# A change to a kernel

A Trainium2 kernel in raw Bass. Each change is traced through the code before it is run; then its result is given, and at the end why.

## The inputs

From the reference program:

~~~python
D_MODEL = 1024
BATCH = 1
SEQ = 256
DEPTH = 1
RET_HEADS = 4
RET_QK_DIM = 128
RET_V_DIM = 256
RET_CHUNK = 128
RET_QK_W = RET_HEADS * RET_QK_DIM
RET_V_W = RET_HEADS * RET_V_DIM
NA_HEADS = 8
NA_HEAD_DIM = 64
NA_W = NA_HEADS * NA_HEAD_DIM
GRID_W = 64
NA_WIN_ROWS = 8
NA_WIN_COLS = 16
NA_Q_BLOCK_COLS = 16
NA_K_BLOCK_COLS = 32
NA_REL_ROWS = 2 * NA_WIN_ROWS - 1
NA_REL_COLS = 2 * NA_WIN_COLS - 1
D_FF = 2816
RMS_EPS = 1e-6
ROPE_BASE = 10000.0
NEG_INF = -1e30
MIX_SPLITS = (RET_QK_W, RET_QK_W, RET_V_W, RET_V_W, NA_W, NA_W, NA_W, D_MODEL, D_MODEL)
MIX_IN_W = sum(MIX_SPLITS)
DEPTH_2 = 2
N_MIXERS = 2
N_MOBA_LAYERS = (DEPTH_2 + 1) // 2
N_DIFF_LAYERS = DEPTH_2 // 2
MOBA_HEAD_DIM = 64
MOBA_HEADS = D_MODEL // MOBA_HEAD_DIM
MOBA_BLOCK = 256
MOBA_TOPK = 3
MOBA_Q_CHUNK = 16
DIFF_HEAD_DIM = 64
DIFF_HEADS = D_MODEL // (2 * DIFF_HEAD_DIM)
DIFF_Q_BLOCK = 128
D_FF_2 = 4 * D_MODEL
ROPE_THETA = 500000.0
MOBA_ROT = MOBA_HEAD_DIM // 4
LN_EPS = 1e-5
def setup_inputs(seed=0):
    out = dict(first_inputs(seed))
    for name, value in second_inputs(seed + 1).items():
        if name != "x":
            out[name + "_2"] = value
    return out
def setup_inputs(seed=0):
    import zlib
    import numpy as np
    out = dict(_drawn_inputs(seed))
    spreads = {}
    factors = {'na_rel_bias': 8.0,
     'ffn2_post_norm': 3.357,
     'diff_lam_q1_2': 5.783,
     'diff_lam_k1_2': 4.168,
     'diff_lam_k2_2': 3.695,
     'diff_subln_g_2': 8.0}
    for name, (base, spread) in spreads.items():
        noise = np.random.default_rng([zlib.crc32(name.encode()), seed]).standard_normal(out[name].shape)
        drawn = base * np.exp(spread * noise) if base else spread * noise
        out[name] = __import__('jax').numpy.asarray(drawn.astype(out[name].dtype))
    for name, factor in factors.items():
        out[name] = (out[name] * factor).astype(out[name].dtype)
    return out
~~~

## The kernel

This version passes the check below. Parts that the changes do not touch are left out, as marked.

~~~python
from contextlib import ExitStack
import math
import numpy as np
import concourse.bass as bass
from concourse import mybir
ALU = mybir.AluOpType
ACT = mybir.ActivationFunctionType
AX = mybir.AxisListType
F32 = mybir.dt.float32
F32R = mybir.dt.float32r
U32 = mybir.dt.uint32
I32 = mybir.dt.int32
# ... lines 13 to 15 left out
D = 1024
KD = D // P
BANK = 512
D_FF = 2816
FF_B = 256
# ... lines 21 to 27 left out
UNIT = 2048
RING = 6
# ... lines 30 to 32 left out
NA_H, NA_D = 8, 64
# ... lines 34 to 36 left out
REL_USED = 2 * GRID_R - 1
# ... lines 38 to 70 left out
LATE = (S_MLP1, S_MLP2)
# ... lines 72 to 115 left out
class Steps:
    def __init__(self, sem):
        self.sem, self.n = sem, 0
    def inc(self, ins):
        ins.then_inc(self.sem, 1)
        self.n += 1
    def wait(self, eng):
        eng.wait_ge(self.sem, self.n)
def two_blocks_kernel(nc, d, out):
    with ExitStack() as ctx:
        def sb(name, shape, dt=F32):
            return ctx.enter_context(nc.sbuf_tensor(name, shape, dt))
        def sem(name):
            return ctx.enter_context(nc.semaphore(name))
# ... lines 130 to 132 left out
        w_raw = sb("w_raw", [P, RING, UNIT])
        lo_w = at("lo_w", [P, RING, UNIT], w_base)
        hi_w = sb("hi_w", [P, RING, UNIT], F32R)
# ... lines 136 to 182 left out
        ps = ctx.enter_context(nc.psum_tensor("ps", [P, 8 * BANK], F32))
        def bank(b, n=1):
# ... lines 185 to 190 left out
        zt = part(2048, NT * D, NT)
# ... lines 192 to 219 left out
        rel = area[0:REL_USED * NA_H, 11264 - P:11264]
        mod_rows = piece_acc[0:96, 0, 0:P]
        row_a, row_g, row_b = (aux[:, i * D:(i + 1) * D] for i in range(3))
# ... lines 223 to 235 left out
        w_landed = [sem(f"w_landed{i}") for i in range(RING)]
        w_hi, w_lo, w_used = sem("w_hi"), sem("w_lo"), sem("w_used")
# ... lines 238 to 241 left out
        part_done = sem("part_done")
        sq_done = sem("sq_done")
        shift_done = sem("shift_done")
        x_quarter, z_quarter = sem("x_quarter"), sem("z_quarter")
        xT_done, xT_out, xT_lo_done = sem("xT_done"), sem("xT_out"), sem("xT_lo_done")
# ... lines 247 to 252 stand in the diff
        ch_act, ch_lo = sem("ch_act"), sem("ch_lo")
        x_new = sem("x_new")
# ... lines 255 to 257 left out
        mod_landed = [sem("mod_landed0"), sem("mod_landed1")]
        mod_step = sem("mod_step")
        piece_done, mod_sums = sem("piece_done"), sem("mod_sums")
# ... lines 261 to 267 stand in the diff
        vecT, vec_out, c_done = sem("vecT"), sem("vec_out"), sem("c_done")
        small_exp, small_in = sem("small_exp"), sem("small_in")
        exponent_done, decay_done = sem("exponent_done"), sem("decay_done")
        ret_s, ret_p, ret_y, ret_sq, ret_out = (sem("ret_" + n) for n in ("scores", "probs", "sums", "squares", "out"))
        gate_rg, gated, half_merged, merged = sem("gate_rg"), sem("gated"), sem("half_merged"), sem("merged")
        rel_zero, rel_in, rel_out, bias_in = (sem(n) for n in ("rel_zero", "rel_in", "rel_out", "bias_in"))
# ... lines 274 to 285 left out
        def wait_part(eng, s, t, n):
            if (t, n) == (1, 1):
                eng.wait_ge(w_used, LAST_UNIT[s] + 1)
            elif (t, n) == (1, 0) and s in BY_UNIT:
                eng.wait_ge(w_used, LAST_UNIT[s])
            else:
                eng.wait_ge(part_done, PARTS_BEFORE[s] + 2 * t + n + 1)
        def out_part(s, t, n):
            return bank(OUT_BANK[s] + 2 * t + n)
        def tile(t):
            return slice(t * P, (t + 1) * P)
        def half_cols(h):
            return slice(h * BANK, (h + 1) * BANK)
        def last_cols(i):
            return slice(BANK + i * BANK // 2, BANK + (i + 1) * BANK // 2)
        @block.sync
        def _(sp):
            def slot_free(u):
                if u >= RING:
                    sp.wait_ge(w_used, u + 1 - RING)
            def unit(u, src, k):
                slot_free(u)
                dst = w_raw[:, ring_slot(u), :].rearrange("p (k n) -> p k n", k=k)
                sp.dma_start(dst, src).then_inc(w_landed[ring_slot(u)], 32)
            def swiglu_in(u, w, i, half):
                slot_free(u)
                dst = w_raw[:, ring_slot(u), :].rearrange("p (k g f) -> p k g f", k=4, g=2)
                for g in range(2):
                    src = w[:, 4 * half:4 * half + 4, g, i * FF_B:(i + 1) * FF_B]
                    sp.dma_start(dst[:, :, g, :], src).then_inc(w_landed[ring_slot(u)], 16)
            def swiglu(u0, w_in, w_out):
                w_in = w_in.rearrange("(k p) (g f) -> p k g f", p=P, g=2)
                w_out = w_out.rearrange("(b k p) n -> p b k n", p=P, k=2)
                def out_unit(u, i):
                    slot_free(u)
                    dst = w_raw[:, ring_slot(u), :].rearrange("p (k n) -> p k n", k=2)
                    src = w_out[:, i:i + 1, :, :].rearrange("p b k n -> p (b k) n")
                    sp.dma_start(dst, src).then_inc(w_landed[ring_slot(u)], 32)
# ... lines 324 to 364 left out
            def qkv_out(u0, w_in, w_out):
                w_in = w_in.rearrange("(k p) n -> p k n", p=P)
                w_out = w_out.rearrange("(k p) n -> p k n", p=P)
                for b, (name, j) in enumerate(QKV_BLOCKS):
                    for half in range(2):
# ... lines 370 to 387 stand in the diff
            w_mix = d["w_mix_in"][0].rearrange("(k p) n -> p k n", p=P)
            for b, (name, j) in enumerate(MIX_BLOCKS):
                for half in range(2):
# ... lines 391 to 407 left out
            for t in range(NT):
                for h in range(2):
                    if (t, h) == (1, 1):
                        continue
                    if (t, h) == (0, 1):
                        sp.wait_ge(side_fin, 1)
                    else:
                        sp.wait_ge(x_fin, max(2 * t + h, 1))
                    sp.dma_start(out[0, tile(t), half_cols(h)], x[:, t, half_cols(h)]).then_inc(stored, 16)
            for i in range(2):
                cols = last_cols(i)
                sp.wait_ge(x_fin, 3 + i)
                sp.dma_start(out[0, tile(1), cols], x[:, 1, cols]).then_inc(stored, 16)
            sp.wait_ge(stored, 16 * (NT * 2 + 1))
        @block.tensor
        def _(pe):
# ... lines 424 to 429 left out
            def in_unit(u, lhs, c0, banks, first, last, ch=None, part=False, tiles=range(NT), middle=None):
                low_ready(u)
                rhi = hi_w[:, ring_slot(u), :].rearrange("p (k n) -> p k n", k=4)
                rlo = lo_w[:, ring_slot(u), :].rearrange("p (k n) -> p k n", k=4)
                for t in tiles:
# ... lines 435 to 442 left out
                    if t == NT - 1:
                        mm.then_inc(w_used, 1)
                    elif part:
                        mm.then_inc(part_done, 1)
            def down_part(u, h, c0, t, n, first, last):
                rhi = hi_w[:, ring_slot(u), :].rearrange("p (k n) -> p k n", k=2)
                rlo = lo_w[:, ring_slot(u), :].rearrange("p (k n) -> p k n", k=2)
                for k in range(2):
                    mm = three(bank(2 * t + n), h[0][:, h[2] + c0 + k, tile(t)], h[1][:, h[2] + c0 + k, tile(t)],
                               rhi[:, k, half_cols(n)], rlo[:, k, half_cols(n)], first and k == 0, last and k == 1)
                return mm
            def down_unit(u, h, c0, first):
# ... lines 455 to 458 left out
                mm.then_inc(w_used, 1)
            def down_tail(s, units, last_T, src, lo_done=hidT_lo):
# ... lines 461 to 470 left out
                for (u, h, c0, b), n in order:
# ... lines 472 to 474 left out
                    if u == units[-1][0]:
                        mm.then_inc(part_done, 1)
                for u, h, c0, b in units:
                    mm = down_part(u, h, c0, 1, 0, False, u == units[-1][0])
                mm.then_inc(part_done, 1)
                for i, (u, h, c0, b) in enumerate(units):
                    down_part(u, h, c0, 1, 1, False, u == units[-1][0]).then_inc(w_used, 1)
# ... lines 482 to 485 left out
            def x_quarter_T(b, t, h, src):
                if b == 0:
                    pe.wait_ge(ld_x[t][h], 16)
                elif b - 1 in RMS_STAGES:
                    pe.wait_ge(x_quarter, quarter(b - 1, t, h))
                else:
                    pe.wait_ge(z_quarter, quarter(b - 1 - S_MOBA, t, h))
                for c in range(4):
                    off = first_chunk(c) if (b, t, h) == (0, 0, 0) else quarter_bank(b, t, h) * BANK + c * P
                    mm = pe.transpose(ps[:, off:off + P], src[:, t, (4 * h + c) * P:(4 * h + c + 1) * P], ident[:, :])
                mm.then_inc(xT_done, 1)
            def entry_unit(u, b, t, block, half, between=None):
# ... lines 498 to 511 left out
                if t == NT - 1:
                    mm.then_inc(w_used, 1)
            def late_T(b, pair):
                if pair == 0:
                    pe.wait_ge(z_half, LATE.index(b) + 1)
                else:
                    pe.wait_ge(z_quarter, quarter(b - 1 - S_MOBA, 0, 0))
                for c in (2 * pair, 2 * pair + 1):
                    off = chunk_bank(b, 0, 0, c) * BANK + c * P
                    mm = pe.transpose(ps[:, off:off + P], zt[:, 0, c * P:(c + 1) * P], ident[:, :])
                mm.then_inc(xT_done if pair else xT_half, 1)
            def opening_parts(u):
                return [w[:, ring_slot(u), :].rearrange("p (k n) -> p k n", k=4) for w in (hi_w, lo_w)]
# ... lines 525 to 531 left out
            def first_unit():
                pe.wait_ge(first_x, 1)
                pe.wait_ge(first_hi, 1)
                by_high(0, 0, 0)
                x_quarter_T(0, 1, 0, x)
                pe.wait_ge(first_hi, 2)
                by_high(0, 0, 1)
                pe.wait_ge(first_lo, 1)
# ... lines 540 to 542 left out
                pe.wait_ge(first_hi, 3)
                by_high(0, 0, 2)
                pe.wait_ge(w_hi, 1)
                by_high(0, 0, 3)
                x_quarter_T(0, 0, 1, x)
# ... lines 548 to 550 left out
                x_quarter_T(0, 1, 1, x)
# ... lines 552 to 560 left out
                mm.then_inc(w_used, 1)
            def second_unit():
                for t in range(NT):
                    pe.wait_ge(xT_lo_done, entry_quarter(0, t, 1))
                    for k in range(4):
                        if t == 0 and k < 2:
                            pe.wait_ge(first_hi, 4 + k)
                        if t == 0 and k == 2:
                            pe.wait_ge(w_hi, 2)
                        by_high(1, t, k)
                pe.wait_ge(first_lo, 2)
# ... lines 572 to 576 left out
                mm.then_inc(w_used, 1)
            def entry(u0, b, src):
                def second_tile_T():
                    x_quarter_T(b, 1, 0, src)
                    x_quarter_T(b, 1, 1, src)
                first_three = [(u0, 0, 0), (u0 + 1, 0, 1), (u0 + 2, 1, 0)]
                for u, block, half in first_three:
                    entry_unit(u, b, 0, block, half, second_tile_T if src is zt and block == 1 else None)
# ... lines 585 to 588 left out
            def late_entry(u0, b):
                n = LATE.index(b)
                def weights(u):
                    return [w[:, ring_slot(u), :].rearrange("p (k n) -> p k n", k=4) for w in (hi_w, lo_w)]
                def x_high(u, block, half, t, ks, parts=(0, 1)):
                    for k in ks:
                        for part in parts:
                            mm = pe.matmul(bank(4 + 2 * block + t), xT_hi[:, 4 * half + k, tile(t)], weights(u)[part][:, k, :],
                                           start=half == 0 and k == 0 and part == 0, stop=False)
                    return mm
                def x_low(u, block, half, t, ks):
                    for k in ks:
                        mm = pe.matmul(bank(4 + 2 * block + t), xT_lo[:, 4 * half + k, tile(t)], weights(u)[0][:, k, :],
                                       start=False, stop=half == 1 and k == 3)
                    return mm
# ... lines 604 to 614 stand in the diff
                x_high(u0 + 2, 1, 0, 0, (2, 3), (0,))
                pe.wait_ge(xT_lo_done, quarter(b, 0, 0))
                x_low(u0, 0, 0, 0, (2, 3))
# ... lines 618 to 629 stand in the diff
                x_high(u0, 0, 0, 1, range(4))
                pe.wait_ge(xT_lo_done, quarter(b, 1, 0))
                x_low(u0, 0, 0, 1, range(4)).then_inc(w_used, 1)
                pe.wait_ge(xT_lo_done, quarter(b, 1, 1))
                x_high(u0 + 1, 0, 1, 1, range(4))
                x_low(u0 + 1, 0, 1, 1, range(4)).then_inc(w_used, 1)
                x_high(u0 + 2, 1, 0, 1, range(4))
                x_low(u0 + 2, 1, 0, 1, range(4)).then_inc(w_used, 1)
# ... lines 638 to 691 left out
            def mlp(s, u0, b0, t0):
                def up_turned(j):
# ... lines 694 to 699 left out
                    whi = hi_w[:, ring_slot(u), :].rearrange("p (k f) -> p k f", k=KD)
                    wlo = lo_w[:, ring_slot(u), :].rearrange("p (k f) -> p k f", k=KD)
                    for f in range(2):
                        dst, cols = bank(pair + f), slice(f * P, (f + 1) * P)
# ... lines 704 to 710 left out
                    mm.then_inc(w_used, 1)
# ... lines 712 to 731 left out
                down_tail(s, [(u0 + turned_down(j), turned_hT[j % 4], 0, t0 + j) for j in range(N_TURN - 3, N_TURN)],
                          lambda: None, None if s == S_MLP2 else zt, turned_lo_done)
# ... lines 734 to 738 left out
            def idle_products(n):
                for _ in range(n):
# ... lines 741 to 752 stand in the diff
            second_unit()
            for t in range(NT):
# ... lines 755 to 779 left out
            def na_scores_of(pair):
# ... lines 781 to 784 left out
                for e in range(2):
                    row = slice(NA_D * e, NA_D * e + NA_D)
# ... lines 787 to 858 left out
            for t in range(NT):
                in_unit(u + 7, hT, 0, [5, 7], True, False, tiles=[t])
                in_unit(u + 8, xT, 4, [4, 6], False, True, CH_MERGED, part=True, tiles=[t])
                if t == 1:
                    for h in range(2):
                        x_quarter_T(S_FFN2, 0, h, x)
                in_unit(u + 9, xT, 4, [5, 7], False, True, CH_MERGED, part=True, tiles=[t])
            swiglu(S_FFN2, U_FFN2, B_FFN2, x, (0, PIECES_A))
            def attention(s, u0, pb, hb, ab, ch_o, diff):
# ... lines 868 to 874 left out
                def scores(c):
# ... lines 876 to 878 left out
                    for e in range(2):
                        row = slice(HD * e, HD * e + HD)
# ... lines 881 to 903 left out
                def outputs(c):
# ... lines 905 to 908 left out
                    if not diff:
                        mine = [slice(HD * e, HD * e + HD) for e in range(2)]
                        v_of = [slice(c * P + HD * e, c * P + HD * e + HD) for e in range(2)]
# ... lines 912 to 919 left out
                    v_of = slice(c * P, c * P + P)
# ... lines 921 to 933 left out
                    pe.wait_ge(mod_fin, 1)
                    pe.transpose(ps[0:64, 3 * BANK:3 * BANK + P], mod_cols[:, 0:64], ident[:, :]).then_inc(mod_T, 1)
                def modulation_rows_2():
# ... lines 937 to 947 stand in the diff
                                   rhi[:, k, :], rlo[:, k, :], False, k == 3)
                    return mm
                entry(u0, s, zt if diff else x)
# ... lines 951 to 954 left out
                for slot, between, events in DIFF_SLOTS if diff else MOBA_SLOTS:
# ... lines 956 to 967 left out
                            if t == 0:
                                for event in between:
                                    do[event[0]](int(event[1:]))
# ... lines 971 to 983 stand in the diff
                    if slot == 3:
                        if not diff:
                            modulation_rows()
# ... lines 987 to 995 left out
        def _(act):
            def split_hi(u):
                if u >= N_UNITS:
                    return
                act.wait_ge(w_landed[ring_slot(u)], landed(u))
                act.activation(hi_w[:, ring_slot(u), :], w_raw[:, ring_slot(u), :], ACT.Copy).then_inc(w_hi, 1)
            def split_hi_half(u, h):
                cols = slice(h * UNIT // 2, (h + 1) * UNIT // 2)
                act.wait_ge(w_landed[ring_slot(u)], landed(u))
                ins = act.activation(hi_w[:, ring_slot(u), cols], w_raw[:, ring_slot(u), cols], ACT.Copy)
                if h == 1:
                    ins.then_inc(w_hi, 1)
            def chunk_his(first, n, off, dst, dst0, scale=None):
                for k in range(n):
                    act.wait_ge(chunksT, first + (k | 1) + 1 - (CH_RET + KD if first >= CH_DIFF_O else CH_RET))
                    src = ps[:, off(k):off(k) + SEQ]
                    act.activation(dst[:, dst0 + k, :], src, ACT.Copy,
                                   scale=1.0 if scale is None else scale[:, k:k + 1]).then_inc(ch_act, 1)
            def quarter_out(b, t, h, scale, offset=None):
# ... lines 1015 to 1018 left out
                for c in range(4):
# ... lines 1020 to 1022 left out
                    if offset is None:
                        ins = act.activation(dst, src, ACT.Copy, scale=scale[:, k:k + 1])
# ... lines 1025 to 1029 left out
            def late_pair(b, pair):
                scale, offset = aff_a[:, b - S_MOBA, :], aff_b[:, b - S_MOBA, :]
                if pair == 0:
                    act.wait_ge(xT_half, LATE.index(b) + 1)
# ... lines 1034 to 1047 left out
            def root_of(s, t):
                act.wait_ge(var_done, NT * ROOTED.index(s) + t + 1)
                act.activation(root[:, t:t + 1], moments[:, t, 1:2], ACT.Sqrt, bias=ln_eps[:, 0:1]).then_inc(root_done, 1)
            def normalise(s, t):
                act.wait_ge(shift_done, 2 * (s - S_MOBA) + t + 1)
                for h in range(2):
                    z = zt[:, t, half_cols(h)]
                    act.activation(z, z, ACT.Identity, scale=rstd[:, t:t + 1], bias=shift[:, t:t + 1])\
                       .then_inc(z_quarter, 1)
            def out_squares(s, t, n):
                wait_part(act, s, t, n)
                act.activation(sq_dump[:, 2 * t + n, :], out_part(s, t, n), ACT.Square, accum_out=sq[:, t, n:n + 1]).then_inc(sq_done, 1)
            def x_squares(s, t):
                if s >= 0:
                    act.wait_ge(x_quarter, quarter(s, t, 1))
                act.activation(zt[:, t, :], x[:, t, :], ACT.Square, accum_out=sq_x[:, t:t + 1]).then_inc(xsq_done, 1)
# ... lines 1064 to 1106 left out
            def swiglu(u0, b0, n, between=None):
                def activation(b, i):
                    act.wait_ge(w_used, u0 + 2 if i == 0 else u0 + 3 * i + 1 + (i == N_FF - 1) * -1)
                    if i >= 1:
                        act.wait_ge(hid_done, b)
                    for t in range(NT):
                        pair = 4 + 2 * (i % 2)
                        ins = act.activation(act_s[:, t, 0:FF_B], ps[:, (pair + t) * BANK:(pair + t) * BANK + FF_B],
                                             ACT.Silu, scale=rstd_x[:, t:t + 1])
                    ins.then_inc(act_done, 1)
                def hidden_hi(b, i):
# ... lines 1118 to 1120 left out
                    act.activation(hi[:, c0:c0 + 2, :], ps[:, off:off + 2 * SEQ].rearrange("p (c n) -> p c n", c=2),
                                   ACT.Copy).then_inc(hidT_hi, 1)
# ... lines 1123 to 1147 left out
            def mlp(u0, b0, t0):
                def activation(b, i):
                    act.wait_ge(w_used, u0 + 2 if i == 0 else u0 + 4 * i)
                    if i >= 1:
                        act.wait_ge(hid_done, b)
                    pair = 4 + 2 * (i % 2)
                    act.activation(act_s, bank(pair, 2).rearrange("p (t n) -> p t n", t=NT), ACT.Relu)\
                       .then_inc(act_done, 1)
                def hidden_hi(b, i):
# ... lines 1157 to 1159 left out
                    act.activation(hi[:, c0:c0 + 4, :], bank(pair, 2).rearrange("p (c n) -> p c n", c=4),
                                   ACT.Copy).then_inc(hidT_hi, 1)
                def low_part(j):
                    act.wait_ge(w_used, u0 + turned_up(j) + 1)
# ... lines 1164 to 1166 left out
                    act.activation(turned_lo, pair[:, :, 1, :], ACT.Copy).then_inc(up_low, 1)
                def turned_hi(j):
                    act.wait_ge(up_sq, t0 + j + 1)
                    hi, _, c0 = turned_hT[j % 4]
                    act.activation(hi[:, c0:c0 + 2, :], turned_sq, ACT.Copy).then_inc(turned_hi_done, 1)
# ... lines 1172 to 1194 left out
            act.dma_start(vec_rows[0:KD, :], d["ffn1_pre_norm"].rearrange("o (k p) -> (o k) p", p=P)).then_inc(ld_gain, 16)
            act.wait_ge(table_zero, 2)
            act.activation(table_in[:, 1:2], table_in[:, 0:1], ACT.Copy)
# ... lines 1198 to 1214 stand in the diff
            for k in range(2):
                cols = slice(k * BANK, (k + 1) * BANK)
                act.activation(hi_w[:, 1, cols], w_raw[:, 1, cols], ACT.Copy).then_inc(first_hi, 1)
            act.activation(hi_w[:, 1, UNIT // 2:UNIT], w_raw[:, 1, UNIT // 2:UNIT], ACT.Copy).then_inc(w_hi, 1)
# ... lines 1219 to 1227 left out
            def mix_out(b):
                name, j = MIX_BLOCKS[b]
                act.wait_ge(w_used, U_MIX + 2 * b + 2)
# ... lines 1231 to 1240 left out
                func = {"rg": ACT.Silu, "gr": ACT.Sigmoid, "gn": ACT.Sigmoid}.get(name, ACT.Copy)
                col = slice(j * BANK, (j + 1) * BANK)
# ... lines 1243 to 1249 left out
            for slot in range(2 * N_MIX):
                if slot % 2 == 0 and slot >= 2:
                    mix_out(slot // 2 - 1)
                if 0 <= slot - 17 < NA_H:
# ... lines 1254 to 1257 left out
                    act.activation(na_probsT[h % 2], bank(2), ACT.Copy).then_inc(at_p, 1)
# ... lines 1259 to 1269 left out
                if slot in (5, 6, 10, 11):
                    h = (5, 6, 10, 11).index(slot)
# ... lines 1272 to 1283 left out
                if 0 <= slot - 19 < NA_H and slot % 2 == 1:
                    pair = (slot - 19) // 2
                    act.wait_ge(at_o, 2 * pair + 2)
                    act.activation(hT_hi[:, pair, :], ps[:, 3 * BANK:3 * BANK + SEQ], ACT.Copy).then_inc(ch_act, 1)
# ... lines 1288 to 1300 left out
            def attention(u0, pb, hb, ab, ch_o, diff):
                def project_out(b):
                    name, j = QKV_BLOCKS[b]
                    n = 2 * j + (name == "k")
                    act.wait_ge(w_used, u0 + 2 * b + 2)
# ... lines 1306 to 1311 left out
                def weights_out(c):
# ... lines 1313 to 1316 left out
                    act.activation(dst[:, 0:n], ps[:, 2 * BANK:2 * BANK + n], ACT.Copy).then_inc(at_p, 1)
# ... lines 1318 to 1338 left out
                def modulation_rows(n):
                    act.wait_ge(mod_T, n + 1)
                    rows, off = (32, 3 * BANK + SEQ) if n else (64, 3 * BANK)
                    act.activation(mod_rows[0:rows, :], ps[0:rows, off:off + P], ACT.Copy).then_inc(mod_row, 1)
# ... lines 1343 to 1353 left out
                def last_heads_out():
                    act.wait_ge(headT, hb + 4)
                    act.wait_ge(headT_out, hb + 3)
                    act.activation(k2T[1], bank(0, 2).rearrange("p (c n) -> p c n", c=4), ACT.Copy).then_inc(headT_out, 1)
# ... lines 1358 to 1443 left out
        def _(vec):
            steps = Steps(vec_step)
            def then(ins):
                steps.inc(ins)
                steps.wait(vec)
            def split_lo(u):
                if u >= N_UNITS:
                    return
                vec.wait_ge(w_hi, u + 1)
                vec.tensor_tensor(lo_w[:, ring_slot(u), :], w_raw[:, ring_slot(u), :], hi_w[:, ring_slot(u), :].bitcast(F32),
                                  ALU.subtract).then_inc(w_lo, 1)
            def split_lo_half(u, h):
                cols = slice(h * UNIT // 2, (h + 1) * UNIT // 2)
                vec.wait_ge(w_hi, u + 1)
                ins = vec.tensor_tensor(lo_w[:, ring_slot(u), cols], w_raw[:, ring_slot(u), cols],
# ... lines 1459 to 1461 left out
                else:
                    steps.wait(vec)
                    ins.then_inc(w_lo, 1)
            def chunk_los(first, n, off, hi, lo, dst0, scale=None):
                for k in range(n):
# ... lines 1467 to 1469 left out
                    if scale is None:
                        ins = vec.tensor_tensor(lo[:, dst0 + k, :], src, h, ALU.subtract)
                    else:
                        ins = vec.scalar_tensor_tensor(out=lo[:, dst0 + k, :], in0=src, scalar=scale[:, k:k + 1],
                                                       in1=h, op0=ALU.mult, op1=ALU.subtract)
                    ins.then_inc(ch_lo, 1)
            def late_split(b, t, h, pair=None):
# ... lines 1477 to 1479 left out
                if pair == 0:
                    vec.wait_ge(xT_hi_pair, LATE.index(b) + 1)
# ... lines 1482 to 1486 left out
                vec.wait_ge(xT_hi_done, 4 * LATE.index(b) + 2 * t + h + 1)
# ... lines 1488 to 1528 left out
            def rms_part(s, row, weight, t, n):
# ... lines 1530 to 1532 left out
                steps.inc(vec.scalar_tensor_tensor(out=zt[:, t, half_cols(n)], in0=out_part(s, t, n), scalar=weight,
                                                   in1=row[:, half_cols(n)], op0=ALU.mult, op1=ALU.mult))
            def rms_finish(s, t):
# ... lines 1536 to 1540 left out
                for h in range(2):
                    xh = x[:, t, half_cols(h)]
                    vec.scalar_tensor_tensor(out=xh, in0=zt[:, t, half_cols(h)], scalar=rstd[:, t:t + 1], in1=xh,
# ... lines 1544 to 1559 left out
                split_lo(next_unit + 3)
            def ln_gated(s, t, h):
                wait_part(vec, s, t, h)
# ... lines 1563 to 1569 stand in the diff
                steps.inc(vec.scalar_tensor_tensor(out=z, in0=x[:, t, half_cols(h)], scalar=ALPHA, in1=z, op0=ALU.mult,
                                                   op1=ALU.add))
            def ln_stats(t, h):
                steps.wait(vec)
                steps.inc(vec.bn_stats(bst[:, t, h, :], zt[:, t, half_cols(h)]))
# ... lines 1575 to 1577 left out
            def ln_variance(s, t):
                steps.wait(vec)
                vec.bn_aggr(moments[:, t, :], bst[:, t, :, :].rearrange("p c n -> p (c n)")).then_inc(var_done, 1)
                vec.wait_ge(var_done, NT * ROOTED.index(s) + t + 1)
                steps.inc(vec.tensor_scalar(half_var[:, t:t + 1], moments[:, t, 1:2], -0.5, -0.5 * LN_EPS, ALU.mult, ALU.add))
            def ln_rstd(s, t):
                y, h = newton[:, 2, 3:4], newton[:, 3, 3:4]
                vec.wait_ge(root_done, NT * ROOTED.index(s) + t + 1)
# ... lines 1586 to 1591 left out
            def ln_finish(t):
                v = newton[:, 0, 3:4]
                steps.wait(vec)
# ... lines 1595 to 1600 left out
            def after_ln(s, next_unit):
                b = s + 1
                ln_part(s, 0, 0)
                ln_part(s, 0, 1)
                ln_variance(s, 0)
                ln_rstd(s, 0)
# ... lines 1607 to 1612 stand in the diff
                    ln_summed(1, 1)
                    late_split(b, 0, 0, 1)
                    ln_stats(1, 1)
# ... lines 1616 to 1635 left out
            def x_update(s, t):
                vec.wait_ge(z_quarter, quarter(s - S_MOBA, t, 1))
                then(vec.tensor_tensor(x[:, t, :], zt[:, t, :], row_g, ALU.mult))
                vec.tensor_tensor(x[:, t, :], x[:, t, :], row_b, ALU.add).then_inc(x_new, 1)
            def finish():
                def centred(t, h):
                    z = zt[:, t, half_cols(h)]
                    steps.inc(vec.scalar_tensor_tensor(out=z, in0=z, scalar=moments[:, t, 0:1], in1=row_g[:, half_cols(h)],
                                                       op0=ALU.subtract, op1=ALU.mult))
                def shifted(t, h):
                    steps.wait(vec)
                    vec.scalar_tensor_tensor(out=x[:, t, half_cols(h)], in0=zt[:, t, half_cols(h)], scalar=rstd[:, t:t + 1],
                                             in1=row_b[:, half_cols(h)], op0=ALU.mult, op1=ALU.add).then_inc(x_fin, 1)
# ... lines 1649 to 1658 left out
                steps.wait(vec)
                then(vec.bn_aggr(moments[:, 1, :], bst[:, 1, 0, :]))
                vec.tensor_scalar(centre, moments[:, 1, 0:1], -1.0 / 32.0, None, ALU.mult).then_inc(last_centre, 1)
                steps.inc(vec.tensor_scalar(half_mean, moments[:, 1, 0:1], 0.5, None, ALU.mult))
                steps.inc(vec.tensor_scalar(half_var_0, moments[:, 1, 1:2], 0.5, LN_EPS, ALU.mult, ALU.add))
                ln_gated(S_MLP2, 1, 1)
                z = zt[:, 1, half_cols(1)]
                steps.wait(vec)
                vec.scalar_tensor_tensor(out=z, in0=x[:, 1, half_cols(1)], scalar=ALPHA, in1=z, op0=ALU.mult, op1=ALU.add,
                                         accum_out=total_1).then_inc(last_sum, 1)
                vec.wait_ge(last_sum, 1)
                steps.inc(vec.tensor_scalar(distance, total_1, 1.0 / D, half_mean, ALU.mult, ALU.subtract))
                steps.inc(vec.tensor_scalar(moments[:, 1, 0:1], total_1, 1.0 / D, half_mean, ALU.mult, ALU.add))
                steps.wait(vec)
# ... lines 1673 to 1685 left out
                steps.wait(vec)
                for i in range(2):
                    cols = last_cols(i)
                    vec.scalar_tensor_tensor(out=x[:, 1, cols], in0=zt[:, 1, cols], scalar=rstd[:, 1:2], in1=row_b[:, cols],
# ... lines 1690 to 1696 left out
            def piece_half(p, half, buf):
                vec.wait_ge(mod_landed[half], 16 * p + 16)
                acc = piece_acc[:, 0, :]
                for k in range(4):
# ... lines 1701 to 1706 left out
                    else:
                        vec.wait_ge(mod_step, KD * p + c)
                        ins = vec.scalar_tensor_tensor(out=acc, in0=row, scalar=c_act[:, c:c + 1], in1=acc,
# ... lines 1710 to 1716 left out
            def mod_columns(n, b, c0, cols):
                vec.wait_ge(mod_sums, n)
                for g in range(4):
                    rows = slice(32 * g, 32 * g + 32)
                    src = ps[rows, b * BANK:b * BANK + 4 * cols].rearrange("p (c g) -> p c g", g=4)[:, :, g]
                    ins = vec.tensor_tensor(mod_cols[rows, c0:c0 + cols], src, adab_cols[rows, c0:c0 + cols], ALU.add)
                then(ins)
            def swiglu(u0, b0, first, p0, n_pieces, between=None, sums=None):
                def product(b, i):
# ... lines 1726 to 1728 left out
                    for t in range(NT):
                        off = (4 + 2 * (i % 2) + t) * BANK + FF_B
                        ins = vec.scalar_tensor_tensor(out=hid[:, t, 0:FF_B], in0=ps[:, off:off + FF_B],
# ... lines 1732 to 1894 left out
            steps.wait(vec)
# ... lines 1896 to 1900 left out
            vec.wait_ge(first_hi, 2)
            low_half(0, 0).then_inc(first_lo, 1)
# ... lines 1903 to 1907 left out
            steps.wait(vec)
# ... lines 1909 to 1912 left out
            steps.wait(vec)
            low_part(lo[:, 2, :], second[2], 2, hi[:, 2, :]).then_inc(xT_out, 1)
            low_part(lo[:, 3, :], second[3], 3, hi[:, 3, :]).then_inc(xT_lo_done, 1)
            vec.wait_ge(w_hi, 1)
# ... lines 1917 to 1919 left out
            vec.wait_ge(first_hi, 5)
            low_half(1, 0).then_inc(first_lo, 1)
            vec.wait_ge(w_hi, 2)
# ... lines 1923 to 1933 left out
            for slot in range(2 * N_MIX):
# ... lines 1935 to 1960 left out
                if slot in (2, 4):
# ... lines 1962 to 1965 left out
                    for t in range(NT):
# ... lines 1967 to 1975 left out
                        ins = vec.tensor_tensor(b, tm[2], tm[3], ALU.add)
# ... lines 1977 to 2026 left out
            for n in range(2):
                vec.wait_ge(w_used, u + n + 1)
# ... lines 2029 to 2033 left out
            def merge(n):
                vec.wait_ge(w_used, u + 4 + 2 * n)
# ... lines 2036 to 2050 left out
            def attention(u0, pb, hb, ab, ch_o, diff):
# ... lines 2052 to 2086 left out
                def combine(c):
# ... lines 2088 to 2095 left out
                    for t, cols in enumerate([slice(0, P), slice(P, 3 * P)]):
                        ins = vec.scalar_tensor_tensor(out=probs_w[:, cols], in0=probs[c % 2][:, 3 * P:6 * P][:, cols],
# ... lines 2098 to 2100 left out
                def shares(c):
# ... lines 2102 to 2106 left out
                    for t, cols in enumerate([slice(0, P), slice(P, 3 * P)]):
                        n = (t + 1) * P
                        ins = vec.tensor_tensor(both[:, :, cols], both[:, :, cols],
# ... lines 2110 to 2159 left out
                for slot, between, events in ATTENTION:
# ... lines 2161 to 2171 left out
                    if slot in (2, 4, 8):
                        rotate((2, 4, 8).index(slot))
# ... lines 2174 to 2242 left out
            mlp(U_MLP2, B_MLP2, T_MLP2, S_DIFF)
            finish()
        @block.gpsimd
# ... lines 2246 to 2254 stand in the diff
                pool.dma_start(dst, src.to_broadcast([P, D])).then_inc(ld_row, 16)
            ada = [d["ada_w_2"][layer].rearrange("(k p) n -> p k n", p=P) for layer in range(2)]
            def modulation(p0, n, buf):
# ... lines 2258 to 2280 left out
            pool.wait_ge(rel_zero, 1)
            pad = GRID - 1 - REL_C // 2
            for h in range(NA_H):
                pool.dma_start(rel[h * REL_USED:(h + 1) * REL_USED, pad:pad + REL_C],
                               d["na_rel_bias"][0, h, 8 - GRID_R:7 + GRID_R, :]).then_inc(rel_in, 16)
            pool.wait_ge(rel_in, 16 * NA_H)
            pool.dma_start(rel_dram.rearrange("r (q c) -> r q c", c=P),
                           rel.unsqueeze(1).broadcast_to([REL_USED * NA_H, GRID, P])).then_inc(rel_out, 16)
            pool.wait_ge(rel_out, 16)
            def bias_of(h):
                if h >= 2:
                    pool.wait_ge(at_m, h - 1)
                for r in range(GRID_R):
                    src = bass.AP(tensor=rel_dram.tensor, offset=(h * REL_USED + GRID_R - 1 - r) * GRID * P + GRID - 1,
                                  ap=[[P - 1, GRID], [GRID * P, GRID_R], [1, GRID]])
                    rows = slice((r % 2) * GRID, (r % 2 + 1) * GRID)
# ... lines 2297 to 2300 left out
            row(row_a, d["mix_post_norm"])
# ... lines 2302 to 2316 left out
            for n, s in enumerate((S_MOBA, S_MLP1, S_DIFF, S_MLP2)):
                layer, j = n // 2, n % 2
                r0 = 48 * layer + 24 * j + 16
                row(row_a, mod_dram[r0:r0 + KD, :].rearrange("k p -> (k p)").unsqueeze(0))
# ... lines 2321 to 2332 left out
            z = zt[:, 0, half_cols(1)]
            pool.wait_ge(ld_row, 16 * 3 * (S_MLP2 - S_MOBA + 2))
            pool.wait_ge(side_normed, 1)
            pool.tensor_tensor(z, z, row_g[:, half_cols(1)], ALU.mult).then_inc(side_gated, 1)
            pool.wait_ge(side_gated, 1)
            pool.tensor_tensor(x[:, 0, half_cols(1)], z, row_b[:, half_cols(1)], ALU.add).then_inc(side_fin, 1)
# ... lines 2339 to 2372 left out
~~~

## The check

Each version is built for the chip and then run in the instruction-level simulator with its race detector on. The run must end, and the outputs must be finite and agree with the reference within bounds. A version can fail by a data race, a semaphore race, a deadlock, NaN or inf, wrong values, a read of memory that it has not written, or a refusal by the build. The simulator fills memory that was never written with NaN and refuses most reads of bytes that still belong to an earlier tile. The race detector takes semaphore waits and drains, with what follows from them, as order. Queue order serves between TensorE's matmuls and transposes, except in the row-tile case below; on another engine it does not order a compute instruction's write after an earlier compute instruction's read, whatever the distance. It also counts as data races, when nothing orders them, two engines on one PSUM bank and 32-partition quadrant, reads included; two matmuls from different row tiles of one tiling mode into one bank and quadrant; and two Pool instructions in which different Q7 cores both read or both write the same 16 partitions, the cores being counted from each operand's start partition. A wait on an engine's compute instruction covers its earlier compute instructions. Most reads of SBUF or PSUM bytes last written under another tensor's name are refused, padding included.

## Change 1, to the kernel above

~~~diff
--- before.py
+++ after.py
@@ -247,6 +247,7 @@
         var_done, root_done = sem("var_done"), sem("root_done")
         xT_pair, xT_lo_pair = sem("xT_pair"), sem("xT_lo_pair")
         z_half, xT_half = sem("z_half"), sem("xT_half")
+        third_part_taken = sem("third_part_taken")
         xT_hi_pair, xT_hi_done = sem("xT_hi_pair"), sem("xT_hi_done")
         norm_in, norm_root = sem("norm_in"), sem("norm_root")
         chunksT = sem("chunksT")
@@ -261,7 +262,8 @@
         vec_step, pool_step = sem("vec_step"), sem("pool_step")
         ld_ident, ld_x = sem("ld_ident"), [[sem(f"ld_x{t}{h}") for h in range(2)] for t in range(NT)]
         table_zero, still_zero = sem("table_zero"), sem("still_zero")
-        first_landed, first_hi, first_lo = sem("first_landed"), sem("first_hi"), sem("first_lo")
+        first_landed = [sem(f"first_landed{k}") for k in range(3)]
+        first_hi, first_lo = sem("first_hi"), sem("first_lo")
         first_x, first_x_hi = sem("first_x"), sem("first_x_hi")
         ld_gain = sem("ld_gain")
         ld_vec, ld_vec2, ld_const, ld_row, ld_tab = sem("ld_vec"), sem("ld_vec2"), sem("ld_const"), sem("ld_row"), sem("ld_tab")
@@ -370,18 +372,18 @@
                         square(u0 + 2 * b + half, w_in, QKV_COL[name] // BANK + j, half)
                 for i in range(4):
                     square(u0 + 2 * len(QKV_BLOCKS) + i, w_out, i % 2, i // 2)
-            def first_half(w, half):
+            def first_piece(w, k, done, n):
                 dst = w_raw[:, 0, :].rearrange("p (k g f) -> p k g f", k=4, g=2)
                 w = w.rearrange("(k p) (g f) -> p k g f", p=P, g=2)
-                for g in range(2):
-                    sp.dma_start(dst[:, 2 * half:2 * half + 2, g, :], w[:, 2 * half:2 * half + 2, g, 0:FF_B])\
-                        .then_inc(w_landed[0] if half else first_landed, 16)
+                sp.dma_start(dst[:, k, :, :], w[:, k, :, 0:FF_B]).then_inc(done, n)
             def quarter_in(t, h):
                 sp.dma_start(x[:, t, half_cols(h)], d["x"][0, tile(t), half_cols(h)]).then_inc(ld_x[t][h], 16)
             quarter_in(0, 0)
-            first_half(d["ffn1_w_in"][0], 0)
+            first_piece(d["ffn1_w_in"][0], 0, first_landed[0], 16)
+            first_piece(d["ffn1_w_in"][0], 1, first_landed[1], 16)
             quarter_in(1, 0)
-            first_half(d["ffn1_w_in"][0], 1)
+            first_piece(d["ffn1_w_in"][0], 2, first_landed[2], 16)
+            first_piece(d["ffn1_w_in"][0], 3, w_landed[0], 32)
             quarter_in(0, 1)
             quarter_in(1, 1)
             swiglu(U_FFN1, d["ffn1_w_in"][0], d["ffn1_w_out"][0])
@@ -604,11 +606,12 @@
                 low_ready(u0)
                 pe.wait_ge(xT_hi_pair, n + 1)
                 x_high(u0, 0, 0, 0, (0, 1))
+                pe.wait_ge(w_hi, u0 + 3)
+                pe.wait_ge(third_part_taken, n + 1)
+                x_high(u0 + 2, 1, 0, 0, (0, 1), (0,))
                 pe.wait_ge(xT_lo_pair, pair_no(b, 0))
                 x_low(u0, 0, 0, 0, (0, 1))
                 x_quarter_T(b, 0, 1, zt)
-                pe.wait_ge(w_hi, u0 + 3)
-                x_high(u0 + 2, 1, 0, 0, (0, 1), (0,))
                 x_low(u0 + 2, 1, 0, 0, (0, 1))
                 pe.wait_ge(xT_hi_done, 4 * n + 1)
                 x_high(u0, 0, 0, 0, (2, 3))
@@ -618,12 +621,13 @@
                 x_low(u0 + 2, 1, 0, 0, (2, 3))
                 low_ready(u0 + 1)
                 pe.wait_ge(xT_hi_done, 4 * n + 2)
-                x_high(u0 + 1, 0, 1, 0, range(4))
+                x_high(u0 + 1, 0, 1, 0, (0, 1, 2))
+                x_quarter_T(b, 1, 0, zt)
+                x_high(u0 + 1, 0, 1, 0, (3,))
                 pe.wait_ge(xT_lo_done, quarter(b, 0, 1))
                 x_low(u0 + 1, 0, 1, 0, (0, 1))
-                x_quarter_T(b, 1, 0, zt)
+                x_quarter_T(b, 1, 1, zt)
                 x_low(u0 + 1, 0, 1, 0, (2, 3))
-                x_quarter_T(b, 1, 1, zt)
                 low_ready(u0 + 2)
                 x_high(u0 + 2, 1, 0, 0, range(4), (1,))
                 pe.wait_ge(xT_hi_done, 4 * n + 3)
@@ -741,12 +745,12 @@
                     pe.matmul(ps[:, 3 * BANK:3 * BANK + SEQ], piece_acc[:, 0, 0:P], piece_acc[:, 0, SEQ:2 * SEQ],
                               start=True, stop=True)
             pe.wait_ge(still_zero, 1)
-            idle_products(2)
+            idle_products(3)
             pe.wait_ge(ld_ident, 16)
+            x_quarter_T(0, 0, 0, x)
             pe.wait_ge(ld_gain, 16)
             pe.transpose(ps[:, 2 * BANK:2 * BANK + KD], vec_rows[0:KD, :], ident[0:KD, 0:KD]).then_inc(vecT, 1)
-            x_quarter_T(0, 0, 0, x)
-            idle_products(1)
+            idle_products(2)
             first_unit()
             pe.wait_ge(ld_vec, VEC_LOADS)
             pe.transpose(ps[:, 3 * BANK:3 * BANK + 32], vec_rows[0:32, :], ident[0:32, 0:32]).then_inc(vecT, 1)
@@ -937,11 +941,11 @@
                     pe.wait_ge(mod_fin, 2)
                     pe.transpose(ps[0:32, 3 * BANK + SEQ:3 * BANK + SEQ + P], mod_cols[:, 64:96], ident[:, :])\
                         .then_inc(mod_T, 1)
-                def last_quarter(n, t, c):
+                def last_chunks(n, t, ks):
                     u = u0 + 14 + n
                     rhi = hi_w[:, ring_slot(u), :].rearrange("p (k n) -> p k n", k=4)
                     rlo = lo_w[:, ring_slot(u), :].rearrange("p (k n) -> p k n", k=4)
-                    for k in range(c, c + 2):
+                    for k in ks:
                         if t == 0:
                             pe.wait_ge(ch_lo, ch_o + 4 + k + 1)
                         mm = three(bank(4 + n + 2 * t), xT_hi[:, 4 + k, tile(t)], xT_lo[:, 4 + k, tile(t)],
@@ -971,13 +975,11 @@
                     elif slot == 14:
                         for n in range(2):
                             low_ready(u0 + 14 + n)
-                            last_quarter(n, 0, 0)
-                            last_quarter(n, 0, 2).then_inc(part_done, 1)
-                        last_quarter(0, 1, 0)
-                        last_quarter(0, 1, 2).then_inc(w_used, 1)
-                        last_quarter(1, 1, 0)
+                            last_chunks(n, 0, range(4)).then_inc(part_done, 1)
+                        last_chunks(0, 1, range(4)).then_inc(w_used, 1)
+                        last_chunks(1, 1, (0, 1, 2))
                         late_T(s + 1, 0)
-                        last_quarter(1, 1, 2).then_inc(w_used, 1)
+                        last_chunks(1, 1, (3,)).then_inc(w_used, 1)
                         late_T(s + 1, 1)
                     for event in events:
                         do[event[0]](int(event[1:]))
@@ -1198,17 +1200,20 @@
             f1 = vec_cols[:, C_F1:C_F1 + KD]
             act.wait_ge(vec_out, 1)
             act.wait_ge(xT_done, 1)
+            def first_split(k, done):
+                cols = slice(k * BANK, (k + 1) * BANK)
+                act.activation(hi_w[:, 0, cols], w_raw[:, 0, cols], ACT.Copy).then_inc(done, 1)
+            act.wait_ge(first_landed[0], 16)
+            first_split(0, first_hi)
             for c in (2, 3):
                 src = ps[:, first_chunk(c):first_chunk(c) + P]
                 act.activation(xT_hi[:, c, tile(0)], src, ACT.Copy, scale=f1[:, c:c + 1]).then_inc(first_x_hi, 1)
-            act.wait_ge(first_landed, 32)
-            for k in range(2):
-                cols = slice(k * BANK, (k + 1) * BANK)
-                act.activation(hi_w[:, 0, cols], w_raw[:, 0, cols], ACT.Copy).then_inc(first_hi, 1)
+            act.wait_ge(first_landed[1], 16)
+            first_split(1, first_hi)
+            act.wait_ge(first_landed[2], 16)
+            first_split(2, first_hi)
             act.wait_ge(w_landed[0], 32)
-            for k, done in ((2, first_hi), (3, w_hi)):
-                cols = slice(k * BANK, (k + 1) * BANK)
-                act.activation(hi_w[:, 0, cols], w_raw[:, 0, cols], ACT.Copy).then_inc(done, 1)
+            first_split(3, w_hi)
             quarter_out(0, 0, 1, f1)
             quarter_out(0, 1, 1, f1)
             act.wait_ge(w_landed[ring_slot(1)], landed(1))
@@ -1563,7 +1568,11 @@
                 if (t, h) == (0, 0):
                     vec.wait_ge(ld_row, 16 * 3 * (s - S_MOBA + 2))
                 z = zt[:, t, half_cols(h)]
-                steps.inc(vec.tensor_tensor(z, out_part(s, t, h), row_a[:, half_cols(h)], ALU.mult))
+                ins = vec.tensor_tensor(z, out_part(s, t, h), row_a[:, half_cols(h)], ALU.mult)
+                if s + 1 in LATE and (t, h) == (1, 0):
+                    ins.then_inc(third_part_taken, 1)
+                else:
+                    steps.inc(ins)
             def ln_summed(t, h):
                 z = zt[:, t, half_cols(h)]
                 steps.wait(vec)
@@ -1607,6 +1616,7 @@
                 ln_shift(0)
                 if b in LATE:
                     ln_gated(s, 1, 0)
+                    vec.wait_ge(third_part_taken, LATE.index(b) + 1)
                     ln_moments(1, 0)
                     ln_gated(s, 1, 1)
                     late_split(b, 0, 0, 0)
@@ -2246,9 +2256,10 @@
         def _(pool):
             def vector(dst, src):
                 pool.dma_start(dst, src).then_inc(ld_vec2, 16)
+            pool.memset(rel[:, :], 0.0).then_inc(rel_zero, 1)
+            pool.wait_ge(first_landed[1], 16)
             for col, name in ((C_MIX, "mix_pre_norm"), (C_F2, "ffn2_pre_norm"), (C_C, "c_2")):
                 pool.dma_start(vec_rows[col:col + KD, :], d[name].rearrange("o (k p) -> (o k) p", p=P)).then_inc(ld_vec, 16)
-            pool.memset(rel[:, :], 0.0).then_inc(rel_zero, 1)
             def const(dst, src):
                 pool.dma_start(dst, src).then_inc(ld_const, 16)
             def row(dst, src):
~~~

### Trace

1. The hunks in order.
 - A new semaphore `third_part_taken`.
 - `first_landed` becomes three semaphores.
 - SP: `first_piece` loads unit 0 (`w_raw` slot 0) as four DMAs.
 - PE `late_entry`: the high products of `u0 + 2` (bank 6) move before the low products and `x_quarter_T(b, 0, 1, zt)`. The transposes of tile 1 also move earlier.
 - PE start: idle products (bank 3) go from 2+1 to 3+2, and `x_quarter_T(0,0,0,x)` goes before the `vecT` transpose (bank 2).
 - PE `last_chunks` replaces `last_quarter` (banks 4 to 7).
 - ACT: the unit 0 splits are interleaved with xT_hi chunks 2 and 3.
 - Vector: `ln_gated` of (1,0) increments the new semaphore, with a wait in `after_ln`.
 - Pool: the `rel` memset goes first, then a wait on `first_landed[1]`, then the vector loads.

2. Shapes of `first_piece`. `dst` is [P,4,2,256], so `dst[:, k, :, :]` is [P,2,256], 512 columns starting at k*512. The source `w[:, k, :, 0:FF_B]` is also [P,2,256], with k selecting rows k*128. ACT's `first_split(k)` takes columns k*BANK to (k+1)*BANK, which is the same 512. All four pieces cover 2048. The last rows are contiguous 256-element runs, legal for the SP queue.

3. Landing counts. Pieces 0, 1 and 2 give 16 each to their own semaphores, and ACT waits for 16 on each. Piece 3 gives 32 to `w_landed[0]`, and ACT waits for 32. The old code reached 32 with two DMAs of 16, so later `landed(u)` values keep their base. A multiple of 16 above 16 on one DMA is supported; the Trainium skill's DMA page says the sequencer adds the excess. `unit` already does this with 32. Each partial wait has a single source, so no other DMA can fill its count. Closed.

4. Vector reads of `w_raw` slot 0. `vec.wait_ge(first_hi, 2)` guards `low_half(0, 0)`. `first_hi` 2 is ACT's split of chunk 1, after its waits on pieces 0 and 1. `w_hi` 1 comes after the waits on pieces 2 and 3. Counts remain first_hi 1, 2, 3 for chunks 0, 1, 2 and w_hi 1 for chunk 3. Unit 1 still adds first_hi 4 and 5. Closed.

5. Does PE lose an implied order because `first_hi` 1 now precedes the xT_hi chunks 2 and 3? `by_high(0,0,0)` needs chunk 0, guarded by `first_x`. `by_high(0,0,1)` waits for first_hi 2, which now follows both chunk copies on ACT. `by_high(0,0,2)` waits for 3. The data reads are covered.

6. The other implied order is PSUM reuse: `x_quarter_T(0, 1, 0, x)` runs after first_hi 1, which no longer implies that ACT has read `first_chunk(2)` and `first_chunk(3)`. Does `quarter_bank(0,1,0)` share their bank? Both maps are left out. This stays a residual risk.

7. Transpose order at the start. Does `vecT` now hit a bank under a reader? It writes bank 2, columns 0 to 7. Formerly the x transposes followed it with no wait for the copy of bank 2, so a chunk in bank 2 would have met that copy; the chunks are elsewhere. ACT waits `vec_out` 1 and then `xT_done` 1, both still reached. PE waits `ld_ident` before the first transpose, and `x_quarter_T` waits `ld_x[0][0]`. Loading the gain depends on nothing from PE. No cycle.

8. Idle products. They write bank 3, columns 0 to 255, from `piece_acc` after `still_zero`. One already followed `x_quarter_T(0,0,0)`, so a second one there meets the same accesses. The next user of bank 3 seen, the 32-row vector transpose, is later on PE, where queue order serves. Closed.

9. Pool. `pool.wait_ge(first_landed[1], 16)` needs only SP's third DMA, issued with no wait before it. The memset of `rel` writes the same bytes; later `rel_zero` users wait as before. The `ld_vec` loads come later, and PE waits `VEC_LOADS`. No cycle.

10. Bank 6 in `late_entry`. For b = S_MLP1 or S_MLP2 the previous stage's outputs are at `bank(4 + n + 2 * t)`, so (t=1, n=0) is bank 6. `x_high(u0 + 2, 1, 0, 0, ...)` writes `bank(4 + 2*1 + 0)`, again bank 6, with start on the first product. It now precedes waits that used to cover vector's reading. The new wait `third_part_taken >= n + 1` is incremented by exactly the instruction that reads `out_part(s, 1, 0)`. For n = 0 that is the increment in stage S_MOBA, for n = 1 the one in S_DIFF. PE has passed the first wait long before the second increment can occur. Closed.

11. Vector's own order. The (1,0) product no longer increments `vec_step`, so the next `steps.wait`, in `ln_summed(1, 0)`, would not cover it. `vec.wait_ge(third_part_taken, LATE.index(b) + 1)` follows at once, before `ln_moments(1, 0)` reads zt. `Steps.n` is not raised in that branch, so its count agrees. The condition `s + 1 in LATE` is false for S_MLP1 (next is S_DIFF) and for S_MLP2, so `finish` keeps `steps.inc`. Closed.

12. Can the new waits deadlock? `ln_gated(s,1,0)` needs `w_used >= LAST_UNIT[s]` if s is in BY_UNIT, otherwise a part count. PE gives the `w_used` count in slot 14, before `late_T`. `w_hi >= u0 + 3` needs ACT's split of unit u0+2, whose slot was freed by unit u0-4, the first output-projection unit. So it can run early, but its place in ACT's queue is left out. If ACT did it after `quarter_out(b, 0, 1)`, a cycle would follow, since that transpose now comes after the wait. No printed line shows this.

13. Accumulation in bank 6: high k=0 starts, high k=1 adds, low k=0,1, then high and low of (2,3), and the low-weight pass `(1,)` later. Only the first product has start. The transposes between go to other banks by the quarter and chunk maps. In bank 4, `x_high(u0+1)` is (0,1,2) then (3,), with no start since half = 1.

14. Tile 1 transposes. `x_quarter_T(b,1,0,zt)` now precedes `xT_lo_done` of (0,1), but follows `xT_hi_done` 4n+2 and `xT_lo_done` of (0,0). Whether (1,0) shares (0,1)'s bank is not seen; the map is left out. (1,1) still follows the wait for (0,1). No `w_used` increment lies between the old and new places, so ACT and vector lose no progress. The transpose waits `z_quarter` itself.

15. `last_chunks`. For each (n,t) the ks are 0 to 3 in order, with stop at k==3. For t=0 `part_done` rises after k=3 as before. For (1,1), k=0,1,2, `late_T(s+1,0)`, then k=3 with `w_used`. `late_T` waits `z_half`, fed by tile 0 parts already signalled. The chunk k=2 moved across it; its operands were awaited in the t=0 pass. Closed.

16. The new and split semaphores add three to the count; the total cannot be formed from the printed lines.

17. Weighing: no fault follows from a printed line. The riskiest new access is the early write of bank 6, closed by `pe.wait_ge(third_part_taken, n + 1)` against the increment on the reading instruction. What remains are the bank maps of steps 6 and 14 (a race) and ACT's split order in step 12 (a deadlock). The forecast is a pass.

Verdict before the run: it passes the check (chance of passing: 80 in 100).

### Result

The version passed the check. It also gave the right result on a Trainium2 chip.

## Why change 1 passed

A near version failed with a data race:

~~~text
PsumBankConflict: PSUM bank conflict (core 0): PE WRITE(ps) and the earlier DVE READ(ps) both use PSUM bank 6, partitions 0-31, and nothing orders them: the earlier instruction is DVE instruction #844 and engine PE is only synchronized with DVE instructions through #843.
Prior Instruction I-9887 : DVE TensorTensor wait:S[w_used]>=117 out=[dt.float32@area_set+3072:[[13824, 128], [1, 512]]] in=[dt.float32@ps_set+3072:[[4096, 128], [1, 512]], dt.float32@aux_set:[[4096, 128], [1, 512]]] op=AluOpType.mult  update:S[vec_step]++1
[cut]
~~~

From that version to this one:

~~~diff
--- before.py
+++ after.py
@@ -248,4 +248,5 @@
         xT_pair, xT_lo_pair = sem("xT_pair"), sem("xT_lo_pair")
         z_half, xT_half = sem("z_half"), sem("xT_half")
+        third_part_taken = sem("third_part_taken")
         xT_hi_pair, xT_hi_done = sem("xT_hi_pair"), sem("xT_hi_done")
         norm_in, norm_root = sem("norm_in"), sem("norm_root")
@@ -607,4 +608,5 @@
                 x_high(u0, 0, 0, 0, (0, 1))
                 pe.wait_ge(w_hi, u0 + 3)
+                pe.wait_ge(third_part_taken, n + 1)
                 x_high(u0 + 2, 1, 0, 0, (0, 1), (0,))
                 pe.wait_ge(xT_lo_pair, pair_no(b, 0))
@@ -1567,5 +1569,9 @@
                     vec.wait_ge(ld_row, 16 * 3 * (s - S_MOBA + 2))
                 z = zt[:, t, half_cols(h)]
-                steps.inc(vec.tensor_tensor(z, out_part(s, t, h), row_a[:, half_cols(h)], ALU.mult))
+                ins = vec.tensor_tensor(z, out_part(s, t, h), row_a[:, half_cols(h)], ALU.mult)
+                if s + 1 in LATE and (t, h) == (1, 0):
+                    ins.then_inc(third_part_taken, 1)
+                else:
+                    steps.inc(ins)
             def ln_summed(t, h):
                 z = zt[:, t, half_cols(h)]
@@ -1611,4 +1617,5 @@
                 if b in LATE:
                     ln_gated(s, 1, 0)
+                    vec.wait_ge(third_part_taken, LATE.index(b) + 1)
                     ln_moments(1, 0)
                     ln_gated(s, 1, 1)
~~~

The easiest place to break is PSUM bank 6. In the late entry, `x_high(u0 + 2, 1, 0, 0, (0, 1), (0,))` writes `bank(4 + 2 * block + t)`, which is 4 + 2 + 0 = 6. The previous stage's tile 1, part 0 output also lies there, and Vector reads it in `ln_gated(s, 1, 0)`.

In the kernel before the change this product stood after `pe.wait_ge(xT_lo_pair, pair_no(b, 0))`. Vector issues `late_split(b, 0, 0, 0)` after that read, so the wait likely covered it; the increment itself is not printed. The change moves the product above that wait.

The near version did the same without a replacement. Its message names PE's write and DVE #844, a `mult` reading `ps_set+3072` (6 × 512), with PE synchronized only through #843. That read updated `vec_step`, on which no printed wait in `late_entry` stands.

Now the read itself increments `third_part_taken`, and `pe.wait_ge(third_part_taken, n + 1)` precedes the write. Vector waits on the same semaphore before `ln_moments(1, 0)`, since this product no longer counts in `vec_step`.

The deciding rule is that two engines on one bank and quadrant must be ordered, even read against write. It is in the check, the message and the Trainium skill's PSUM page.

The trace in hindsight. The forecast was right. Step 10 decided it, with step 11 for Vector's own order: bank 6, one reader, increments at S_MOBA and S_DIFF against waits for 1 and 2. 

Steps 6 and 14 rested on bank maps that are left out, step 12 on ACT's unprinted split order, and step 15 on what raises `z_half`. The pass settles these for the checker: no race and no deadlock. The chip run separately gave the right result. Step 16's untotalled semaphores also fitted, since the version was built.

To carry over. When a TensorE product with a start flag is moved above a wait, find which other engine's last read of that PSUM bank the wait covered, and check that a wait before the product still covers that read, as a wait on a semaphore raised by that read or by a later compute instruction of its engine does. If the read's increment moves to a new semaphore, check that its own engine's later users are still ordered behind it too, by a wait on the new one or on a later compute instruction of that engine, or by a drain.
